# Second-layer attention output boundary: squares taken from PSUM on the scalar engine, post-norm gain folded into the vector evacuation, residual add fused

A Trainium2 kernel in raw Bass, reviewed for correctness before it was run.

## The reference

~~~python
import jax, jax.numpy as jnp
from jax import lax
import numpy as np
D_MODEL = 1024
BATCH = 1
SEQ = 1024
DEPTH = 2
N_MIXERS = 2
N_LAYERS_A = (DEPTH + 1) // 2
N_LAYERS_B = DEPTH // 2
D_FF = 4 * D_MODEL
EPS = 1e-6
CHUNK = 128
A_WIDTH = 2 * D_MODEL
A_GROUPS = 8
A_GROUP_DIM = A_WIDTH // A_GROUPS
B_HEADS = 16
B_HEAD_DIM = D_MODEL // B_HEADS
Q_BLOCK = 128
kernel_name = "hybrid_gmlp_stickbreaking_trunk"
def rms_norm(x, g):
    xf = x.astype(jnp.float32)
    y = xf * lax.rsqrt(jnp.mean(xf * xf, axis=-1, keepdims=True) + EPS)
    return (y * g.astype(jnp.float32)).astype(x.dtype)
def layer_norm(x, g, b):
    xf = x.astype(jnp.float32)
    mu = jnp.mean(xf, axis=-1, keepdims=True)
    xc = xf - mu
    y = xc * lax.rsqrt(jnp.mean(xc * xc, axis=-1, keepdims=True) + EPS)
    return (y * g.astype(jnp.float32) + b.astype(jnp.float32)).astype(x.dtype)
def chunked_gmlp(x, w_in, v_g, v_b, w_s, b_s, w_out):
    bn, s, _ = x.shape
    z = jax.nn.gelu(x @ w_in, approximate=False)
    u, v = jnp.split(z, 2, axis=-1)
    v = layer_norm(v, v_g, v_b)
    nc = s // CHUNK
    v = v.reshape(bn, nc, CHUNK, A_GROUPS, A_GROUP_DIM)
    causal = jnp.tril(jnp.ones((CHUNK, CHUNK), dtype=bool))
    w_causal = jnp.where(causal[None], w_s, jnp.zeros_like(w_s)).astype(v.dtype)
    mixed = jnp.einsum('gts,bcsgd->bctgd', w_causal, v)
    mixed = mixed + b_s.T.astype(v.dtype)[None, None, :, :, None]
    gated = u * mixed.reshape(bn, s, A_WIDTH)
    return gated @ w_out
def stick_breaking_attention(x, w_qkv, w_out):
    bn, s, _ = x.shape
    qkv = (x @ w_qkv).reshape(bn, s, 3, B_HEADS, B_HEAD_DIM)
    q, k, v = qkv[:, :, 0], qkv[:, :, 1], qkv[:, :, 2]
    scale = B_HEAD_DIM ** -0.5
    outs = []
    for blk in range(s // Q_BLOCK):
        q0 = blk * Q_BLOCK
        kv_len = q0 + Q_BLOCK
        qb = q[:, q0:kv_len]
        kb = k[:, :kv_len]
        vb = v[:, :kv_len]
        z = jnp.einsum('bthd,bshd->bhts', qb, kb).astype(jnp.float32) * scale
        t_pos = q0 + jnp.arange(Q_BLOCK)[:, None]
        s_pos = jnp.arange(kv_len)[None, :]
        causal = s_pos < t_pos
        log_keep = jnp.where(causal, jax.nn.log_sigmoid(-z), 0.0)
        survive = lax.cumsum(log_keep, axis=log_keep.ndim - 1, reverse=True) - log_keep
        log_a = jax.nn.log_sigmoid(z) + survive
        a = jnp.where(causal, jnp.exp(log_a), 0.0)
        outs.append(jnp.einsum('bhts,bshd->bthd', a.astype(vb.dtype), vb))
    o = jnp.concatenate(outs, axis=1).reshape(bn, s, D_MODEL)
    return o @ w_out
def squared_relu_mlp(x, w1, w2):
    return jnp.square(jax.nn.relu(x @ w1)) @ w2
def setup_inputs(seed: int = 0) -> dict:
    key = jax.random.key(seed)
    ks = jax.random.split(key, 16)
    f32 = jnp.float32
    def nrm(k, shape, scale):
        return jax.random.normal(k, shape, f32) * scale
    x = jax.random.normal(ks[0], (BATCH, SEQ, D_MODEL), f32)
    norm_mix_pre = 1.0 + nrm(ks[1], (DEPTH, D_MODEL), 0.02)
    norm_mix_post = 1.0 + nrm(ks[2], (DEPTH, D_MODEL), 0.02)
    norm_ffn_pre = 1.0 + nrm(ks[3], (DEPTH, D_MODEL), 0.02)
    norm_ffn_post = 1.0 + nrm(ks[4], (DEPTH, D_MODEL), 0.02)
    a_w_in = nrm(ks[5], (N_LAYERS_A, D_MODEL, 2 * A_WIDTH), D_MODEL ** -0.5)
    a_v_g = 1.0 + nrm(ks[6], (N_LAYERS_A, A_WIDTH), 0.02)
    a_v_b = nrm(ks[7], (N_LAYERS_A, A_WIDTH), 0.02)
    a_w_s = nrm(ks[8], (N_LAYERS_A, A_GROUPS, CHUNK, CHUNK), CHUNK ** -0.5)
    a_b_s = 1.0 + nrm(ks[9], (N_LAYERS_A, A_GROUPS, CHUNK), 0.01)
    a_w_out = nrm(ks[10], (N_LAYERS_A, A_WIDTH, D_MODEL), A_WIDTH ** -0.5)
    b_w_qkv = nrm(ks[11], (N_LAYERS_B, D_MODEL, 3 * D_MODEL), D_MODEL ** -0.5)
    b_w_out = nrm(ks[12], (N_LAYERS_B, D_MODEL, D_MODEL), D_MODEL ** -0.5)
    mlp_w1 = nrm(ks[13], (DEPTH, D_MODEL, D_FF), D_MODEL ** -0.5)
    mlp_w2 = nrm(ks[14], (DEPTH, D_FF, D_MODEL), D_FF ** -0.5)
    return {"x": x, "norm_mix_pre": norm_mix_pre, "norm_mix_post": norm_mix_post,
            "norm_ffn_pre": norm_ffn_pre, "norm_ffn_post": norm_ffn_post,
            "a_w_in": a_w_in, "a_v_g": a_v_g, "a_v_b": a_v_b, "a_w_s": a_w_s,
            "a_b_s": a_b_s, "a_w_out": a_w_out, "b_w_qkv": b_w_qkv, "b_w_out": b_w_out,
            "mlp_w1": mlp_w1, "mlp_w2": mlp_w2}
def reference(x, norm_mix_pre, norm_mix_post, norm_ffn_pre, norm_ffn_post,
              a_w_in, a_v_g, a_v_b, a_w_s, a_b_s, a_w_out,
              b_w_qkv, b_w_out, mlp_w1, mlp_w2):
    for i in range(DEPTH):
        h = rms_norm(x, norm_mix_pre[i])
        j = i // N_MIXERS
        if i % N_MIXERS == 0:
            m = chunked_gmlp(h, a_w_in[j], a_v_g[j], a_v_b[j], a_w_s[j], a_b_s[j], a_w_out[j])
        else:
            m = stick_breaking_attention(h, b_w_qkv[j], b_w_out[j])
        x = x + rms_norm(m, norm_mix_post[i])
        h = rms_norm(x, norm_ffn_pre[i])
        f = squared_relu_mlp(h, mlp_w1[i], mlp_w2[i])
        x = x + rms_norm(f, norm_ffn_post[i])
    return x
_drawn_inputs = setup_inputs
def setup_inputs(seed=0):
    import zlib
    import numpy as np
    out = dict(_drawn_inputs(seed))
    spreads = {}
    factors = {'norm_mix_post': 2.898,
     'norm_ffn_pre': 3.342,
     'norm_ffn_post': 10.38,
     'a_v_g': 33.901,
     'a_v_b': 33.476,
     'a_b_s': 49.698}
    for name, (base, spread) in spreads.items():
        noise = np.random.default_rng([zlib.crc32(name.encode()), seed]).standard_normal(out[name].shape)
        drawn = base * np.exp(spread * noise) if base else spread * noise
        out[name] = __import__('jax').numpy.asarray(drawn.astype(out[name].dtype))
    for name, factor in factors.items():
        out[name] = (out[name] * factor).astype(out[name].dtype)
    return out
~~~

## The kernel before

This version passed the check below.

Parts that the change does not touch are left out, as marked.

~~~python
from contextlib import ExitStack
import concourse.bass as bass
import concourse.mybir as mybir
from concourse.alu_op_type import AluOpType as ALU
F32, F32R, BF16 = mybir.dt.float32, mybir.dt.float32r, mybir.dt.bfloat16
ACT = mybir.ActivationFunctionType
P = 128
D = 1024
TOK = 1024
NT = TOK // P
KT = D // P
FF = 4 * D
AW = 2 * D
GROUPS = 8
UC = 256
US = KT * UC
HALF = 512
HEADS, HD = 16, 64
EPS = 1e-6
SCALE = HD ** -0.5
MASKED = -1.0e30
PASSES = ((0, 0), (0, 1), (1, 0))
CH_A, CH_M = AW // UC, FF // UC
U_V = 0
U_A = U_V + AW // UC
U_V2 = U_A + 2 * CH_A
U_QK = U_V2 + D // UC
U_O = U_QK + 2 * D // UC
U_END = U_O + D // UC
FI_V = 0
FI_A = FI_V + NT * AW // UC
FI_V2 = FI_A + 4 * CH_A
FI_QK = FI_V2 + NT * D // UC
FI_O = FI_QK + 4 * 2 * D // UC
FI_END = FI_O + NT * D // UC
HB = 2 * NT
BI_SET = 0
BI_A = BI_SET + 4
BI_END = BI_A + 4 * CH_A + 16 * (CH_A - 1)
TAIL = BI_A + 20 * (CH_A - 2) + 8
AI_A = 0
# ... lines 42 to 49 left out
UP = up_order()
UP_N = len(UP)
UP_AT = places(UP)
LEAVE = [x for x in UP[:8] if x != (1, 2)] + [(1, 2)] + UP[8:]
COPY_AT = places([x for x in UP if x[1] in (1, 5, 6)])
SUM_AT = places([x for x in LEAVE if x[1] in (3, 2, 7)])
OUT_AT = places([x for x in LEAVE if x[1] in (3, 2, 7, 4)])
COPY_N, SUM_N, OUT_N = len(COPY_AT), len(SUM_AT), len(OUT_AT)
ASUM_AT = places([(c, s) for c, p in UP if p in (4, 7) for s in ((4,) if p == 4 else (3, 1, 2))])
ASUM_N = len(ASUM_AT)
UP_BANK = {0: dict(A=0, B=1, C=5, D=4), 1: dict(A=6, B=7, C=2, D=3)}
CHAIN = {1: "A", 6: "A", 7: "A", 4: "A", 5: "C", 3: "C", 2: "B"}
W_ORDER = (1, 2, 4, 3)
W_OF = {5: 1, 6: 2, 3: 4, 7: 3}
W_SUM_N = 4 * (CH_M - 1)
SLOT = {2: 0, 3: 1, 1: 2, 7: 3, 4: 4, 5: 5, 6: 6}
HALF_T = NT // 2
QUADS = [(p, t) for t in range(HALF_T) for p in (1, 2)]
QUADS += [(p, i) for i in (0, 1) for p in (5, 6, 3, 7, 4)]
QUADS += [(p, i) for p in (5, 6, 3, 7, 4) for i in (2, 3)]
QUAD_AT = places(QUADS)
QUAD_N = len(QUADS)
def quad_bank(q):
    return (2, 3, 0, 1)[q % 4] if q < NT else (2, 3, 4)[(q - NT) % 3]
TAIL_QUADS = {4: (0,), 5: (1, 2), 6: (3,)}
def quad_before(q):
    return max([n for n in range(q) if quad_bank(n) == quad_bank(q)], default=None)
KU = 4
UNITS = CH_M // KU
DOWN_P = (1, 5, 6, 3, 2, 7, 4)
STEPS = 7 * UNITS
# ... lines 81 to 86 left out
DOWN = down_order()
DOWN_N = len(DOWN)
DOWN_AT = places(DOWN)
# ... lines 90 to 94 left out
DOWN_FREE = {0: OUT_AT[(CH_M - 2, 4)] + 1, 1: OUT_AT[(CH_M - 2, 2)] + 1, 2: OUT_AT[(CH_M - 1, 3)] + 1,
# ... lines 96 to 100 left out
O_TURNS = [(2, 0), (2, 1)] + [x for t in range(NT - 2) for x in ((3, t), (2, t + 2))] + [(3, NT - 2), (3, NT - 1)]
O_ORDER = [(u, t) for u in (0, 1) for t in range(NT)] + O_TURNS
O_AT = places(O_ORDER)
O_FREE = FI_O + O_AT[(2, NT - 1)] + 1
def o_bank(u, t):
    return t % 4 if u < 2 else 4 + 2 * (u - 2) + t % 2
def finishes(t):
    after = {0: DOWN_AT[(STEPS - 4, 0)], 1: DOWN_AT[(STEPS - 3, 1)], 2: DOWN_AT[(STEPS - 4, 2)], 3: DOWN_AT[(STEPS - 3, 3)],
             4: DOWN_AT[(STEPS - 2, 0)], 5: DOWN_AT[(STEPS - 1, 1)], 6: DOWN_AT[(STEPS - 2, 2)], 7: DOWN_AT[(STEPS - 1, 3)]}
    return range(after[t], after[t + 1] if t < NT - 1 else DOWN_N)
def wait(eng, sem, value):
    if isinstance(value, int) and value <= 0:
        return
    eng.wait_ge(sem, value)
def post_steps(b, t):
    return (2 * NT + 2) * (b - 1) + 2 * (t + 1) + max(0, t - 5)
def hT_bank(b, t):
    return 4 + 2 * (t % 2) if b else 2
def x_steps(b, t):
    return 6 * (b - 1) + t + 1
def iterate(eng, n, emit):
    emit(0)
    if n > 2:
        with eng.Fori(1, n - 1) as i:
            emit(i)
    if n > 1:
        emit(n - 1)
def mix_item(c):
    return BI_A if isinstance(c, int) and c == 0 else c * 20 + (BI_A - 16)
def s_end(c, bi0, per, extra):
    return bi0 if isinstance(c, int) and c < 0 else c * per + (bi0 + extra + 16)
QP = NT // 2
GH = QP * (QP + 1) // 2
ORDER = (0, 1, 3, 2)
# ... lines 135 to 141 left out
SCORE_BACK = (2, 3, 3, 4, 3, 2, 2, 2)
def build(nc, x, g_mix_pre, g_mix_post, g_ffn_pre, g_ffn_post, w_in, v_g, v_b, w_s, b_s, w_aout,
          w_qkv, w_bout, w1, w2, out):
    ctx = ExitStack()
    with ctx:
        def sem(name):
            return ctx.enter_context(nc.semaphore(name))
# ... lines 149 to 200 left out
        eps = at("eps", [P, 1], F32)
        o_mix = place[0]
        mix_lo = at("mix_lo", [P, 4, P], F32)
        stats = at("stats", [P, NT, AW // UC, 6], F32, o_mix)
        mv = at("mv", [P, NT, 2], F32)
        v_rt = at("v_rt", [P, NT], F32)
        v_rs = at("v_rs", [P, NT], F32)
        vg_c = at("vg_c", [P, AW // P], F32)
        vb_c = at("vb_c", [P, AW // P], F32)
        ss = at("ss", [P, 2, NT], F32)
        rt = at("rt", [P, 2, NT], F32)
        rstd = at("rstd", [P, 2, NT], F32)
        hT2 = [kb("hT2_hi", [P, KT, TOK], F32R, 128), kb("hT2_lo", [P, KT, TOK], F32R, 32)]
        stage_q = kb("stage_q", [P, US], F32, 160)
        wq = [[kb(f"wq{b}_{s}", [P, US], F32R, k + 8 * n) for n, s in enumerate(("hi", "lo"))]
              for b, k in enumerate((168, 0))]
        a_last = [kb("a_last_hi", [P, 2, TOK], F32R, 160), kb("a_last_lo", [P, 2, TOK], F32R, 168)]
        H = [{p: [kb(f"h{layer}_{p}{s}", [P, 4, HALF], F32R, k + 8 * n) for n, s in enumerate(("hi", "lo"))]
              for p, k in zip((1, 5, 6, 3, 2, 7, 4), ks)}
             for layer, ks in enumerate(((168, 0, 16, 32, 48, 96, 112), (168, 0, 16, 32, 96, 48, 112)))]
        W = {p: [kb(f"wu_{p}{s}", [P, 4, P], F32R, 136 + 4 * k + 2 * n) for n, s in enumerate(("hi", "lo"))]
             for k, p in enumerate((1, 2, 5, 6, 3, 7, 4))}
        raw1 = [kb("raw1_0", [P, KT, P], F32, 164), kb("raw1_1", [P, KT, P], F32, 64)]
        S = {1: at("s1", [P, 4, P], F32, o_mix), 2: kb("s2", [P, 4, P], F32, 212), 3: kb("s3", [P, 4, P], F32, 216), 4: kb("s4", [P, 4, P], F32, 214)}
        t2_tmp = [kb(f"t2_tmp{n}", [P, HALF], F32, 208 + 2 * n) for n in range(2)]
# ... lines 226 to 236 left out
        DOWN_W = {1: blk["11"], 5: blk["t"], 6: blk["11"], 3: blk["22"], 2: blk["21"], 7: blk["12"], 4: blk["t"]}
        psum = ctx.enter_context(nc.psum_tensor("psum", [P, 8, HALF], F32))
# ... lines 239 to 242 left out
        xres = [nc.dram_tensor(f"x_res{n}", (TOK, D), F32, kind="Internal").ap() for n in range(3)]
        v_dram = nc.dram_tensor("v_gelu", (AW // UC, P, NT * UC), F32, kind="Internal").ap()
        qk_dram = [nc.dram_tensor(f"qk_{s}", (2 * D, TOK), F32R, kind="Internal").ap() for s in ("hi", "lo")]
        a_dram = nc.dram_tensor("a_forms", (CH_M, P, 7 * HALF), F32, kind="Internal").ap()
        v2_dram = nc.dram_tensor("v_heads", (HEADS // 2, P, NT * 2 * HD), F32, kind="Internal").ap()
# ... lines 248 to 263 left out
        ch_hi = sem("ch_hi")
        ch_lo = sem("ch_lo")
        consts = sem("consts")
        eps_set = sem("eps_set")
        vecs = sem("vecs")
        ws_in = sem("ws_in")
        ws_masked = sem("ws_masked")
        ws_hi = sem("ws_hi")
        x_in = [sem(f"x_in{b}") for b in range(4)]
        g_in = sem("g_in")
        x_out = sem("x_out")
        m_sq = sem("m_sq")
        m_rt = sem("m_rt")
        post = sem("post")
        x_add = sem("x_add")
        x_sq = sem("x_sq")
        x_rt = sem("x_rt")
        pre = sem("pre")
        v_stats = sem("v_stats")
        v_out = [sem(f"v_out{b}") for b in range(2)]
        v_norm = sem("v_norm")
        v_sqrt = sem("v_sqrt")
        v_in = sem("v_in")
        vn_nat = sem("vn_nat")
        vn_hi = sem("vn_hi")
# ... lines 289 to 326 left out
        down_w_hi = sem("down_w_hi")
        down_a_hi = sem("down_a_hi")
        down_w_lo = sem("down_w_lo")
        down_a_lo = sem("down_a_lo")
        down_psum = sem("down_psum")
        down_acc = sem("down_acc")
        block = ctx.enter_context(nc.Block())
        def cols(w, c):
            return w.rearrange("(k p) f -> p k f", p=P)[:, :, bass.ds(c * UC, UC)]
        def rws(w, c):
            return w.rearrange("(r p) n -> p r n", p=P)[:, bass.ds(c * 2, 2), :]
        def x_new(eng, b, t):
            if t < 6:
                eng.wait_ge(x_add, x_steps(b, t))
            else:
                eng.wait_ge(post, post_steps(b, t))
        stage_c = stage[:].rearrange("p (k f) -> p k f", k=KT)
        stage_r = stage[:].rearrange("p (r n) -> p r n", r=2)
        stage_qc = stage_q[:].rearrange("p (k f) -> p k f", k=KT)
        mlp_w1 = [w1[0], w1[1]]
        mlp_w2 = [w2[0], w2[1]]
        def up_raw(c, f):
            return stage_c[:, :, f * P:(f + 1) * P] if c % 2 == 0 else raw1[f][:]
        def up_raw_in(eng, layer, c, f):
            n = layer * (CH_M // 2) + c // 2 + 1
# ... lines 352 to 369 left out
        def before_up(eng, layer):
            if layer == 0:
                eng.wait_ge(back_psum, BI_END)
            else:
                eng.wait_ge(front_psum, FI_END)
        def part(x, n):
            return x[:, n:n + 1, :].rearrange("p o n -> p (o n)")
        @block.sync
        def _(sp):
# ... lines 379 to 381 left out
            def load_x(b, t):
# ... lines 383 to 387 left out
                elif t == 0:
                    wait(sp, pre, 2 * NT * b)
                    wait(sp, x_out, 16 * NT * (b - 1))
                sp.dma_start(xt[t % 4][:], x_from[b][t]).then_inc(x_in[t % 4], 16)
            def load_g(b):
                wait(sp, pre, 2 * NT * min(b, 4))
                if b:
                    g = (g_mix_post, g_ffn_post)[(b - 1) % 2][(b - 1) // 2:(b - 1) // 2 + 1, :]
                    sp.dma_start(gpost[:], g.to_broadcast([P, D])).then_inc(g_in, 16)
                if b < 4:
                    g = (g_mix_pre, g_ffn_pre)[b % 2][b // 2:b // 2 + 1, :]
                    sp.dma_start(gpre[:], g.to_broadcast([P, D])).then_inc(g_in, 16)
            def boundary(b):
                for t in range(NT):
                    if b:
                        x_new(sp, b, t)
                        sp.dma_start(x_to[b][t], xt[t % 4][:]).then_inc(x_out, 16)
                    if t + 4 < NT:
                        load_x(b, t + 4)
# ... lines 407 to 568 left out
            for h in range(2):
                load_qk(h, h)
                load_v(0, h)
            sp.wait_ge(front_psum, FI_O)
            unit(U_O, cols(w_bout, 0), stage_c)
            for b in range(2):
# ... lines 575 to 596 left out
        def _(pool):
# ... lines 598 to 618 left out
            lo(1, 1)
            def add_x(b, t0=0, t1=6):
                for t in range(t0, t1):
                    pool.wait_ge(post, post_steps(b, t))
                    pool.wait_ge(x_in[t % 4], 16 * (2 * b + t // 4 + 1))
                    pool.tensor_tensor(xt[t % 4][:], acc[:, t, :], xt[t % 4][:], ALU.add).then_inc(x_add, 1)
            def lo_units(u0, u1, w=wt, raw=stage):
                with pool.Fori(u0 // 2, u1 // 2) as i:
                    lo(2 * i, 0, w, raw)
                    lo(2 * i + 1, 1, w, raw)
            def w_forms(layer):
# ... lines 630 to 634 left out
                else:
                    pool.wait_ge(down_w_lo, STEPS)
                pool.tensor_tensor(S[1][:], a["12"], a["22"], ALU.add).then_inc(ws_pool, 1)
            def w_forms_next(layer):
                a = {x: up_raw(0, int(x[1]) - 1)[:, 4 * int(x[0]) - 4:4 * int(x[0]), :] for x in ("11", "21")}
# ... lines 640 to 646 left out
            def w_forms_last(b, layer):
                a = {x: up_raw(0, int(x[1]) - 1)[:, 4 * int(x[0]) - 4:4 * int(x[0]), :] for x in ("11", "12")}
                pool.wait_ge(x_sq, NT * (b + 1))
                pool.tensor_tensor(S[3][:], a["11"], a["12"], ALU.subtract).then_inc(ws_pool, 1)
            def up_split(layer, c, p):
# ... lines 652 to 657 left out
                pool.tensor_tensor(h_piece(i, 0), h_piece(i + 4, 0), h_piece(i, 0), ALU.subtract).then_inc(tsum_pool, 1)
                pool.wait_ge(tsum_pool, n + 1)
                pool.tensor_tensor(t2_tmp[i][:], h_piece(i + 4, 1), h_piece(i, 0), ALU.subtract).then_inc(tsum_pool, 1)
            def h_forms_rest(layer, i):
                n = 8 * layer + 4 * i
                q = QUAD_N * layer
                pool.tensor_tensor(h_piece(i + 4, 0), h_piece(i + 4, 1), h_piece(i + 4, 0), ALU.subtract).then_inc(tsum_pool, 1)
                pool.wait_ge(tsum_pool, n + 2)
                pool.wait_ge(quad_psum, q + QUAD_AT[(2, i)] + 1)
                pool.tensor_tensor(h_piece(i, 1), h_piece(i, 1), t2_tmp[i][:], ALU.subtract).then_inc(tsum_pool, 1)
            def mlp_boundary(b, layer):
                w_forms(layer)
                add_x(b, 0, 4)
                w_forms_next(layer)
                add_x(b, 4)
                h_forms(b, layer, 0)
                up_split(layer, 0, 1)
                up_split(layer, 0, 2)
                h_forms_rest(layer, 0)
                h_forms(b, layer, 1)
                up_split(layer, 1, 1)
                up_split(layer, 1, 2)
                h_forms_rest(layer, 1)
                w_forms_last(b, layer)
                for c, p in UP[4:]:
                    up_split(layer, c, p)
                for n in range(STEPS - 1):
# ... lines 685 to 700 left out
            def stick_mult(k, r):
# ... lines 702 to 705 left out
                pool.tensor_tensor(brk[m][e][:, c0:c1], brk[m][e][:, c0:c1], stick[m][e][:, c0 + 1:c1 + 1],
                                   ALU.mult).then_inc(a_done, 1)
            def lo_quarter(n, q):
                c = slice(q * (US // 4), (q + 1) * (US // 4))
# ... lines 710 to 731 left out
        def _(pe):
# ... lines 733 to 789 left out
            ACT_EV, DVE_EV = (act_evac, 0), (dve_evac, FI_V2)
# ... lines 791 to 800 left out
            for t in range(NT):
                n_item(ACT_EV, FI_V + NT + t, t % 4, 1, t, None if t < 4 else 3).then_inc(front_psum, 1)
                if t == 3:
                    pe.wait_ge(ws_masked, 1)
# ... lines 805 to 815 left out
            def n_units(evac, u0, fi0, i, w=wt, h=hT):
                for b in range(2):
                    ready(i * 2 + (u0 + b))
                    for t in range(NT):
                        n_item(evac, i * (2 * NT) + (fi0 + NT * b + t), t % 4, b, t, 3, 0, w, h).then_inc(front_psum, 1)
            with pe.Fori(1, AW // UC // 2) as i:
                n_units(ACT_EV, U_V, FI_V, i)
            def mixing(c, j):
# ... lines 824 to 834 left out
                mm.then_inc(back_psum, 1)
            def up(c, first=False):
                ready(U_A + 2 * c - (0 if first else 1))
                for half in range(2):
                    for f in range(2):
                        j = 2 * half + f
                        wait(pe, ch_lo, c * 4 + (AI_A + j - 3))
                        t_item((act_evac, 0), c * 4 + (FI_A + j), j, 0 if first else 1, f, half).then_inc(front_psum, 1)
                        second = isinstance(c, int) and c == 1
                        for item in (((), (), (0, 1), (2, 3)) if first else ((), (0, 1), (2, 3), ()) if second
# ... lines 845 to 900 left out
                        mm = pe.matmul(psum[:, bank, :], W[p][sw][:, k, :], H[layer][p][sh][:, k, :],
                                       start=(p in (1, 2, 5) and n == 0), stop=(p in (4, 2, 3) and n == 11),
                                       skip_group_check=True)
                        n += 1
                mm.then_inc(up_psum, 1)
            def mlp_up(b, layer):
                pe.wait_ge(quad_lo, QUAD_N * layer + NT)
                up_product(layer, 0, 1)
                if layer == 0:
                    pe.wait_ge(back_evac, BI_END)
                else:
                    pe.wait_ge(dve_evac, FI_END - FI_V2)
                for p in (5, 6, 3):
                    quad(b, layer, p, 0)
                up_product(layer, 0, 2)
                up_product(layer, 1, 1)
                up_product(layer, 1, 2)
                for p, i in QUADS[NT + 3:]:
                    quad(b, layer, p, i)
                for c, p in UP[4:]:
                    if (c, p) == (CH_M - 1, 4):
                        down_product(layer, 0, 0)
                        down_product(layer, 0, 1)
                    if c == 0 and p in (5, 6, 3, 7):
                        pe.wait_ge(quad_lo, QUAD_N * layer + QUAD_AT[(p, 3)] + 1)
# ... lines 926 to 963 left out
            for t in range(NT):
                if t < HALF_T:
                    pe.wait_ge(down_acc, DOWN_AT[(STEPS - 1, t)] + 1)
                pe.wait_ge(hT_done, HB + 2 * t + 2)
                n_item(DVE_EV, FI_V2 + t, t % 4, 0, t, None, t // 4 * UC, wq, hT2).then_inc(front_psum, 1)
                if t in (0, 2, 3):
                    transposes(2, {0: 5, 2: 6, 3: 7}[t])
            ready(U_V2 + 1)
            for t in range(NT):
                n_item(DVE_EV, FI_V2 + NT + t, t % 4, 1, t, 3, 0, wq, hT2).then_inc(front_psum, 1)
            with pe.Fori(1, D // UC // 2) as i:
                n_units(DVE_EV, U_V2, FI_V2, i, wq, hT2)
            with pe.Fori(0, D // UC) as i:
                for b in range(2):
                    ready(i * 2 + (U_QK + b))
                    for j in range(4):
                        t_item(DVE_EV, i * 8 + (FI_QK + 4 * b + j), j, b, j % 2, j // 2, wq, hT2).then_inc(front_psum, 1)
            pe.wait_ge(dve_evac, FI_O - FI_V2)
            def scores(i, k):
                hb, _, _, tb = tile_of(k)
# ... lines 984 to 1049 left out
                values(HEADS // 2 - 1, 2 * QP - 1, g)
            pe.wait_ge(o_split, 2 * HEADS)
            pe.wait_ge(stick_done, HEADS * NT)
            for u, t in O_ORDER:
                if t == 0:
                    ready(U_O + u)
                if u < 2:
                    held = O_AT[(u, t)] - 4
                else:
                    held = O_AT[(u, t - 2)] if t >= 2 else None
                if held is not None and held >= 0:
                    pe.wait_ge(dve_evac, FI_O - FI_V2 + held + 1)
                n_item(None, None, o_bank(u, t), u % 2, t, None).then_inc(front_psum, 1)
                if u == 3 and t in TAIL_QUADS:
                    if t == 4:
                        pe.wait_ge(dve_evac, FI_O - FI_V2 + 2 * NT)
                    for i in TAIL_QUADS[t]:
                        quad(3, 1, 1, i)
                        quad(3, 1, 2, i)
            mlp_up(3, 1)
            mlp_down(1, False)
        @block.scalar
        def _(act):
            def hi(n, b, w=wt, raw=stage):
                act.wait_ge(unit_landed, n * 16 + 16)
                act.activation(w[b][0][:], raw[:], ACT.Copy).then_inc(unit_hi, 1)
            def hi_half(n, h):
                cols_ = slice(h * (US // 2), (h + 1) * (US // 2))
                act.wait_ge(unit_landed, n * 16 + 16)
                ins = act.activation(wt[0][0][:, cols_], stage[:, cols_], ACT.Copy)
                if h:
                    ins.then_inc(unit_hi, 1)
            squares = {"m": 0, "x": 0}
            def square_m(b, t):
                n = NT * (b - 1) + t
                squares["m"] = n + 1
                if b == 3:
                    act.wait_ge(dve_evac, FI_O - FI_V2 + O_AT[(3, t)] + 1)
                elif b == 1:
                    act.wait_ge(back_evac, TAIL + 2 * t + 2)
                else:
                    act.wait_ge(down_acc, DOWN_N * (b // 2 - 1) + finishes(t)[-1] + 1)
                wait(act, m_sq, n)
                act.wait_ge(x_sq, squares["x"])
                act.activation(junk[:], acc[:, t, :], ACT.Square, accum_out=ss[:, 0, t:t + 1]).then_inc(m_sq, 1)
                act.wait_ge(m_sq, n + 1)
                act.activation(rt[:, 0, t:t + 1], ss[:, 0, t:t + 1], ACT.Sqrt, bias=eps[:, 0:1], scale=1.0 / D).then_inc(m_rt, 1)
            def square_x(b, t):
                n = NT * b + t
                squares["x"] = n + 1
                if b:
                    x_new(act, b, t)
                else:
                    act.wait_ge(x_in[t % 4], 16 * (t // 4 + 1))
                wait(act, x_sq, n)
                wait(act, m_sq, squares["m"])
                act.activation(junk[:], xt[t % 4][:], ACT.Square, accum_out=ss[:, 1, t:t + 1]).then_inc(x_sq, 1)
                act.wait_ge(x_sq, n + 1)
                act.activation(rt[:, 1, t:t + 1], ss[:, 1, t:t + 1], ACT.Sqrt, bias=eps[:, 0:1], scale=1.0 / D).then_inc(x_rt, 1)
            def take_hi(b, t):
                for q in range(2):
                    act.wait_ge(hT_psum, HB * (1 if b else 0) + 2 * t + q + 1)
                    act.activation((hT2 if b else hT)[0][:, 4 * q:4 * q + 4, t * P:(t + 1) * P],
                                   psum[:, hT_bank(b, t) + q, :].rearrange("p (k n) -> p k n", k=4),
                                   ACT.Copy).then_inc(front_hi, 1)
            def quad_take(layer, p, i):
                q = QUAD_AT[(p, i)]
                act.wait_ge(quad_psum, QUAD_N * layer + q + 1)
                act.activation(H[layer][p][0][:, :, i * P:(i + 1) * P],
                               psum[:, quad_bank(q), :].rearrange("p (k n) -> p k n", k=4), ACT.Copy).then_inc(quad_hi, 1)
            def up_take(layer, c, p):
                if c:
# ... lines 1122 to 1124 left out
                else:
                    up_raw_in(act, layer, c, 1 if p == 4 else 0)
                act.activation(W[p][0][:], up_src(c, p), ACT.Copy).then_inc(up_hi, 1)
            def boundary(b):
                layer, onward = b // 2 - 1, b < 4
# ... lines 1130 to 1156 left out
                square_m(b, 7)
                if onward:
                    take_hi(b, 4)
                    square_x(b, 6)
                    take_hi(b, 5)
                    square_x(b, 7)
                    take_hi(b, 6)
                    take_hi(b, 7)
                    act.wait_ge(down_psum, DOWN_N)
                    hi(U_V2 + 1, 1, wq, stage_q)
            def boundary_up(b, layer):
                for t in range(NT):
                    square_m(b, t)
                    for i in TAIL_QUADS.get(t, ()):
                        quad_take(layer, 1, i)
                        quad_take(layer, 2, i)
                    if t == NT - 2:
                        if b == 1:
                            act.wait_ge(tail_first, 1)
                        else:
                            act.wait_ge(front_psum, O_FREE)
                        up_take(layer, 0, 1)
                        up_take(layer, 0, 2)
                    if t:
                        square_x(b, t - 1)
# ... lines 1182 to 1193 left out
            def up_copy_out(layer, c, p):
# ... lines 1195 to 1197 left out
                bank = UP_BANK[c % 2][CHAIN[p]]
                act.activation(e_buf[p][:], psum[:, bank, :], ACT.Copy).then_inc(up_copy, 1)
            def up_relu_out(layer, c, p):
                n = OUT_AT[(c, p)]
# ... lines 1202 to 1209 left out
            def down_slot_free(layer, n, ups):
                if n >= 3:
                    act.wait_ge(down_psum, DOWN_N * layer + max(DOWN_AT[(n - 3, tp)] for tp in range(HALF_T)) + 1)
                else:
                    act.wait_ge(up_psum, max(up_ready(layer, CH_M - 1, x) for x in ups))
            def down_take_a(layer, n):
                down_slot_free(layer, n, ((6,), (2, 7), (4,))[min(n, 2)])
                act.wait_ge(a_in[n % 2], 16 * (layer * (STEPS // 2) + n // 2 + 1))
                act.activation(ring_a[n % 3][0][:], a_raw[n % 2][:], ACT.Copy).then_inc(down_a_hi, 1)
            def down_take_w(layer, n):
                v, p = layer * UNITS + n // 7, DOWN_P[n % 7]
# ... lines 1221 to 1225 left out
                src = early["11"] if n == 0 else DOWN_W[p]
                act.activation(ring_w[n % 3][0][:], src[:], ACT.Copy).then_inc(down_w_hi, 1)
            def down_take(layer, n):
                down_take_a(layer, n)
# ... lines 1230 to 1263 left out
            for t in range(NT):
                act.wait_ge(front_psum, FI_V + t + (2 if t % 2 == 0 else 1))
                act.activation(vring[:, 0, t, :], psum[:, 4 + t // 2, (t % 2) * UC:(t % 2 + 1) * UC],
                               ACT.Gelu).then_inc(act_evac, 1)
# ... lines 1268 to 1270 left out
            for t in range(NT):
                act.wait_ge(front_psum, FI_V + NT + t + 1)
                act.activation(vring[:, 1, t, :], psum[:, t % 4, 0:UC], ACT.Gelu).then_inc(act_evac, 1)
                if t == 3:
                    for q in range(2):
                        act.wait_ge(back_psum, q + 1)
                        act.activation(wsT[:, 4 * q:4 * q + 4, 0, :], psum[:, 4 + q, :].rearrange("p (g n) -> p g n", g=4),
                                       ACT.Copy).then_inc(ws_hi, 1)
            hi(U_V + 3, 1)
            act.wait_ge(act_evac, FI_V + 2 * NT)
# ... lines 1281 to 1303 left out
            def gate_chunk(c, ab):
# ... lines 1305 to 1312 left out
                def gated_hi(j):
                    act.wait_ge(back_evac, mix_item(c) + (j + 1))
                    act.wait_ge(back_psum, s_end(c - 2, BI_A, 20, 8))
                    act.activation(a_buf[ab][0][:, j % 2, (j // 2) * HALF:(j // 2 + 1) * HALF], psum[:, j, :],
                                   ACT.Copy).then_inc(ch_hi, 1)
                gelu(0)
                gelu(1)
# ... lines 1320 to 1323 left out
                if last:
                    act.wait_ge(front_psum, FI_A + 4 * CH_A)
                    hi(c * 2 + (U_A + 1), 1)
                gelu(3)
# ... lines 1328 to 1343 left out
            for u in range(D // UC):
                b = u % 2
                act.wait_ge(front_psum, FI_V2 + (u + 1) * NT)
                hi(U_V2 + u + 2, b, wq, stage_q)
                act.wait_ge(dve_evac, (u + 1) * NT)
                for j in range(2):
                    act.dma_start(v2_dram[2 * u + j], v2ring[b][:, j].rearrange("p t s d -> p (t s d)")).then_inc(v2_out[b], 16)
            def qk_step(i, last=False):
                for b in range(2):
# ... lines 1353 to 1355 left out
                    for j in range(4):
                        act.wait_ge(front_psum, i * 8 + (FI_QK + 4 * b + j + 1))
                        act.activation(dst[0][:, j % 2, (j // 2) * HALF:(j // 2 + 1) * HALF], psum[:, j, :],
                                       ACT.Copy).then_inc(front_hi, 1)
                    if not last:
                        hi(i * 2 + (U_QK + b + 2), b, wq, stage_q)
                    act.wait_ge(dve_evac, i * 8 + (FI_QK - FI_V2 + 4 * b + 4))
                    for s in range(2):
                        act.dma_start(qk_dram[s].rearrange("(u p) n -> p u n", p=P)[:, bass.ds(4 * i + 2 * b, 2), :].bitcast(F32),
# ... lines 1365 to 1382 left out
            def keys_in(i, n, g):
# ... lines 1384 to 1386 left out
                act.activation(aT[n % 2][:, g * HALF + c0:(g + 1) * HALF], psum[:, 4 + gi % 2, c0:HALF],
                               ACT.Copy).then_inc(aT_in, 1)
            def out_hi(i, r):
                h2, g = r // 2, r % 2
                half = slice(h2 * HD, (h2 + 1) * HD)
                act.wait_ge(av_done, i * (2 * GH) + groups_before(2 * r + 2))
                act.activation(hT[0][half, bass.ds(i, 1), g * HALF:(g + 1) * HALF], psum[half, 6 + g:7 + g, :],
                               ACT.Copy).then_inc(o_hi, 1)
            def att_step(i):
                first, last = isinstance(i, int) and i == 0, isinstance(i, int) and i == HEADS // 2 - 1
# ... lines 1397 to 1415 left out
                        keys_in(i, n, 2)
                    if more:
                        keep_tile(i, 2 * n + 5)
                    if here > 3:
                        keys_in(i, n, 3)
                    if first and n in (4, 5):
                        hi_half(U_O, n - 4)
                    if last and n == 2 * QP - 1:
                        hi(U_O + 1, 1)
            iterate(act, HEADS // 2, att_step)
            out_hi(HEADS // 2 - 1, 3)
            for u in range(2, D // UC):
                act.wait_ge(front_psum, FI_O + (u - 1) * NT)
                hi(U_O + u, u % 2)
            boundary_up(3, 1)
            mlp(3, 1)
            boundary(4)
        @block.vector
        def _(dve):
            def post_norm(b, t):
                n = NT * (b - 1) + t
                before = post_steps(b, t - 1)
                dve.wait_ge(m_rt, n + 1)
                dve.reciprocal(rstd[:, 0, t:t + 1], rt[:, 0, t:t + 1]).then_inc(post, 1)
                dve.wait_ge(post, before + 1)
                if t == 0:
                    dve.wait_ge(g_in, 16 * (1 + 2 * (b - 1) + 2) if b < 4 else 16 * 8)
                dve.scalar_tensor_tensor(acc[:, t, :], acc[:, t, :], rstd[:, 0, t:t + 1], gpost[:], ALU.mult, ALU.mult).then_inc(post, 1)
                if t >= 6:
                    dve.wait_ge(post, before + 2)
                    dve.wait_ge(x_in[t % 4], 16 * (2 * b + t // 4 + 1))
                    dve.tensor_tensor(xt[t % 4][:], acc[:, t, :], xt[t % 4][:], ALU.add).then_inc(post, 1)
            def pre_norm(b, t):
                n = NT * b + t
                dve.wait_ge(x_rt, n + 1)
                dve.reciprocal(rstd[:, 1, t:t + 1], rt[:, 1, t:t + 1]).then_inc(pre, 1)
                dve.wait_ge(pre, 2 * n + 1)
                if b == 0 and t == 0:
                    dve.wait_ge(g_in, 16)
                dst = acc[:, t, :] if b else h_nat[t % 2][:]
                if b == 0:
                    wait(dve, hT_psum, 2 * t - 2)
                dve.scalar_tensor_tensor(dst, xt[t % 4][:], rstd[:, 1, t:t + 1], gpre[:], ALU.mult, ALU.mult).then_inc(pre, 1)
            hi_count = [0]
            def take_lo(b, t):
# ... lines 1461 to 1809 left out
            for u in range(D // UC):
# ... lines 1811 to 1813 left out
                for t in range(NT):
                    dve.wait_ge(front_psum, FI_V2 + u * NT + t + 1)
                    c0 = t // 4 * UC if u == 0 else 0
                    if u == 0 and t < HALF_T:
                        dve.wait_ge(front_psum, FI_V2 + t + HALF_T + 1)
                    dve.tensor_copy(v2ring[b][:, :, t, :, :],
                                    psum[:, t % 4, c0:c0 + UC].rearrange("p (h s d) -> p h s d", h=2, s=2)).then_inc(dve_evac, 1)
            def qk_lo(i, last=False):
                for b in range(2):
                    buf = a_last if last and b else a_buf[b]
                    for j in range(4):
                        dst = (slice(None), j % 2, slice((j // 2) * HALF, (j // 2 + 1) * HALF))
                        dve.wait_ge(front_hi, i * 8 + (hi_count[0] + 4 * b + j + 1))
                        ins = dve.tensor_tensor(buf[1][dst], psum[:, j, :], buf[0][dst].bitcast(F32), ALU.subtract)
                        ins.then_inc(dve_evac, 1)
            with dve.Fori(0, D // UC - 1) as i:
                qk_lo(i)
# ... lines 1831 to 1842 left out
            def sticks(i, k):
# ... lines 1844 to 1848 left out
                keep = z_of(k)[:, 0:(tb + 1) * P][:, ::-1]
                dve.tensor_tensor_scan(row, keep, unused, 1.0, ALU.mult, ALU.bypass).then_inc(stick_done, 1)
            def out_lo(i, r):
                h2, g = r // 2, r % 2
# ... lines 1853 to 1867 left out
                    out = None if n % 2 == 0 or (first and n == 1) else (i, n // 2 - 1) if n > 1 else (i - 1, 3)
                    for g in range(4):
                        if more and g % 2 == 0:
                            sticks(i, 2 * n + 4 + g // 2)
                    if out:
                        out_lo(*out)
            iterate(dve, HEADS // 2, att_step)
            out_lo(HEADS // 2 - 1, 3)
            def o_part(u, t):
                dve.wait_ge(front_psum, FI_O + O_AT[(u, t)] + 1)
                if u == 0 and t == 0:
                    dve.wait_ge(av_done, GH * HEADS)
                return dve.tensor_copy(acc[:, t, u * UC:(u + 1) * UC], psum[:, o_bank(u, t), 0:UC])
            for u, t in O_ORDER[:2 * NT]:
                o_part(u, t).then_inc(dve_evac, 1)
            def o_finish(t):
                first = O_AT[(3, t - 1)] + 1 if t else 2 * NT
                for u, m in O_ORDER[first:O_AT[(3, t)] + 1]:
                    o_part(u, m).then_inc(dve_evac, 1)
            boundary_up(3, 1, o_finish)
            mlp(3, 1)
            boundary(4)
INPUTS = ["x", "norm_mix_pre", "norm_mix_post", "norm_ffn_pre", "norm_ffn_post", "a_w_in", "a_v_g", "a_v_b",
          "a_w_s", "a_b_s", "a_w_out", "b_w_qkv", "b_w_out", "mlp_w1", "mlp_w2"]
def kernel(**inputs):
# ... lines 1893 to 1897 left out
    for name in INPUTS:
        a = np.ascontiguousarray(inputs[name])
        arrays[name + "_in"] = a
        ap[name] = nc.dram_tensor(name + "_in", a.shape, F32, kind="ExternalInput").ap()
    y = nc.dram_tensor("y_out", (TOK, D), F32, kind="ExternalOutput").ap()
# ... lines 1903 to 1908 left out
~~~

## The change

The change shortens the path from the attention output projection to the second MLP. The scalar engine squares each 256-column projection piece straight from PSUM into `o_ss` and then sums four partial sums per token tile, so it no longer waits for the copy into `acc`. The vector engine multiplies by `gpost` while it evacuates, so the post-norm and the residual add become one `scalar_tensor_tensor` into `xt`. Pool drops its residual adds at this boundary, and the `post` and `x_add` counts are adjusted to match.

~~~diff
--- before.py
+++ after.py
@@ -112,13 +112,15 @@
     if isinstance(value, int) and value <= 0:
         return
     eng.wait_ge(sem, value)
 def post_steps(b, t):
-    return (2 * NT + 2) * (b - 1) + 2 * (t + 1) + max(0, t - 5)
+    if b == 3:
+        return (2 * NT + 2) * 2 + 2 * (t + 1)
+    return (2 * NT + 2) * (b - 1) - (2 if b > 3 else 0) + 2 * (t + 1) + max(0, t - 5)
 def hT_bank(b, t):
     return 4 + 2 * (t % 2) if b else 2
 def x_steps(b, t):
-    return 6 * (b - 1) + t + 1
+    return 6 * (b - (2 if b > 3 else 1)) + t + 1
 def iterate(eng, n, emit):
     emit(0)
     if n > 2:
         with eng.Fori(1, n - 1) as i:
@@ -209,8 +211,10 @@
         vb_c = at("vb_c", [P, AW // P], F32)
         ss = at("ss", [P, 2, NT], F32)
         rt = at("rt", [P, 2, NT], F32)
         rstd = at("rstd", [P, 2, NT], F32)
+        o_ss = at("o_ss", [P, NT, 4], F32)
+        o_ss_in = at("o_ss_in", [P, NT, 4], F32)
         hT2 = [kb("hT2_hi", [P, KT, TOK], F32R, 128), kb("hT2_lo", [P, KT, TOK], F32R, 32)]
         stage_q = kb("stage_q", [P, US], F32, 160)
         wq = [[kb(f"wq{b}_{s}", [P, US], F32R, k + 8 * n) for n, s in enumerate(("hi", "lo"))]
               for b, k in enumerate((168, 0))]
@@ -272,8 +276,9 @@
         x_in = [sem(f"x_in{b}") for b in range(4)]
         g_in = sem("g_in")
         x_out = sem("x_out")
         m_sq = sem("m_sq")
+        o_sq = sem("o_sq")
         m_rt = sem("m_rt")
         post = sem("post")
         x_add = sem("x_add")
         x_sq = sem("x_sq")
@@ -335,9 +340,9 @@
             return w.rearrange("(k p) f -> p k f", p=P)[:, :, bass.ds(c * UC, UC)]
         def rws(w, c):
             return w.rearrange("(r p) n -> p r n", p=P)[:, bass.ds(c * 2, 2), :]
         def x_new(eng, b, t):
-            if t < 6:
+            if t < 6 and b != 3:
                 eng.wait_ge(x_add, x_steps(b, t))
             else:
                 eng.wait_ge(post, post_steps(b, t))
         stage_c = stage[:].rearrange("p (k f) -> p k f", k=KT)
@@ -666,11 +671,13 @@
                 pool.wait_ge(quad_psum, q + QUAD_AT[(2, i)] + 1)
                 pool.tensor_tensor(h_piece(i, 1), h_piece(i, 1), t2_tmp[i][:], ALU.subtract).then_inc(tsum_pool, 1)
             def mlp_boundary(b, layer):
                 w_forms(layer)
-                add_x(b, 0, 4)
+                if b == 1:
+                    add_x(b, 0, 4)
                 w_forms_next(layer)
-                add_x(b, 4)
+                if b == 1:
+                    add_x(b, 4)
                 h_forms(b, layer, 0)
                 up_split(layer, 0, 1)
                 up_split(layer, 0, 2)
                 h_forms_rest(layer, 0)
@@ -909,8 +916,9 @@
                 if layer == 0:
                     pe.wait_ge(back_evac, BI_END)
                 else:
                     pe.wait_ge(dve_evac, FI_END - FI_V2)
+                    pe.wait_ge(o_sq, 4 * NT)
                 for p in (5, 6, 3):
                     quad(b, layer, p, 0)
                 up_product(layer, 0, 2)
                 up_product(layer, 1, 1)
@@ -1058,12 +1066,14 @@
                 else:
                     held = O_AT[(u, t - 2)] if t >= 2 else None
                 if held is not None and held >= 0:
                     pe.wait_ge(dve_evac, FI_O - FI_V2 + held + 1)
+                    pe.wait_ge(o_sq, held + 1)
                 n_item(None, None, o_bank(u, t), u % 2, t, None).then_inc(front_psum, 1)
                 if u == 3 and t in TAIL_QUADS:
                     if t == 4:
                         pe.wait_ge(dve_evac, FI_O - FI_V2 + 2 * NT)
+                        pe.wait_ge(o_sq, 2 * NT)
                     for i in TAIL_QUADS[t]:
                         quad(3, 1, 1, i)
                         quad(3, 1, 2, i)
             mlp_up(3, 1)
@@ -1079,20 +1089,34 @@
                 ins = act.activation(wt[0][0][:, cols_], stage[:, cols_], ACT.Copy)
                 if h:
                     ins.then_inc(unit_hi, 1)
             squares = {"m": 0, "x": 0}
+            def o_square(u, t):
+                n = O_AT[(u, t)]
+                act.wait_ge(front_psum, FI_O + n + 1)
+                if n >= 4:
+                    act.wait_ge(o_sq, n - 3)
+                elif n == 0:
+                    act.wait_ge(x_sq, NT * 3)
+                    act.wait_ge(m_sq, NT * 2)
+                if u >= 2:
+                    act.wait_ge(x_sq, squares["x"])
+                act.activation(junk[:, n % 4 * UC:(n % 4 + 1) * UC], psum[:, o_bank(u, t), 0:UC], ACT.Square,
+                               accum_out=o_ss[:, t, u:u + 1]).then_inc(o_sq, 1)
             def square_m(b, t):
                 n = NT * (b - 1) + t
                 squares["m"] = n + 1
-                if b == 3:
-                    act.wait_ge(dve_evac, FI_O - FI_V2 + O_AT[(3, t)] + 1)
-                elif b == 1:
+                if b == 1:
                     act.wait_ge(back_evac, TAIL + 2 * t + 2)
-                else:
+                elif b != 3:
                     act.wait_ge(down_acc, DOWN_N * (b // 2 - 1) + finishes(t)[-1] + 1)
                 wait(act, m_sq, n)
                 act.wait_ge(x_sq, squares["x"])
-                act.activation(junk[:], acc[:, t, :], ACT.Square, accum_out=ss[:, 0, t:t + 1]).then_inc(m_sq, 1)
+                if b == 3:
+                    act.wait_ge(o_sq, O_AT[(3, t)] + 1)
+                    act.activation(o_ss_in[:, t, :], o_ss[:, t, :], ACT.Copy, accum_out=ss[:, 0, t:t + 1]).then_inc(m_sq, 1)
+                else:
+                    act.activation(junk[:], acc[:, t, :], ACT.Square, accum_out=ss[:, 0, t:t + 1]).then_inc(m_sq, 1)
                 act.wait_ge(m_sq, n + 1)
                 act.activation(rt[:, 0, t:t + 1], ss[:, 0, t:t + 1], ACT.Sqrt, bias=eps[:, 0:1], scale=1.0 / D).then_inc(m_rt, 1)
             def square_x(b, t):
                 n = NT * b + t
@@ -1102,8 +1126,10 @@
                 else:
                     act.wait_ge(x_in[t % 4], 16 * (t // 4 + 1))
                 wait(act, x_sq, n)
                 wait(act, m_sq, squares["m"])
+                if b == 3:
+                    act.wait_ge(o_sq, min(4 * NT, O_AT[(3, min(t + 1, NT - 1))] + 1))
                 act.activation(junk[:], xt[t % 4][:], ACT.Square, accum_out=ss[:, 1, t:t + 1]).then_inc(x_sq, 1)
                 act.wait_ge(x_sq, n + 1)
                 act.activation(rt[:, 1, t:t + 1], ss[:, 1, t:t + 1], ACT.Sqrt, bias=eps[:, 0:1], scale=1.0 / D).then_inc(x_rt, 1)
             def take_hi(b, t):
@@ -1165,8 +1191,12 @@
                     act.wait_ge(down_psum, DOWN_N)
                     hi(U_V2 + 1, 1, wq, stage_q)
             def boundary_up(b, layer):
                 for t in range(NT):
+                    if b == 3:
+                        first = O_AT[(3, t - 1)] + 1 if t else 2 * NT
+                        for u, m in O_ORDER[first:O_AT[(3, t)] + 1]:
+                            o_square(u, m)
                     square_m(b, t)
                     for i in TAIL_QUADS.get(t, ()):
                         quad_take(layer, 1, i)
                         quad_take(layer, 2, i)
@@ -1424,9 +1454,10 @@
                         hi(U_O + 1, 1)
             iterate(act, HEADS // 2, att_step)
             out_hi(HEADS // 2 - 1, 3)
             for u in range(2, D // UC):
-                act.wait_ge(front_psum, FI_O + (u - 1) * NT)
+                for t in range(NT):
+                    o_square(u - 2, t)
                 hi(U_O + u, u % 2)
             boundary_up(3, 1)
             mlp(3, 1)
             boundary(4)
@@ -1439,8 +1470,12 @@
                 dve.reciprocal(rstd[:, 0, t:t + 1], rt[:, 0, t:t + 1]).then_inc(post, 1)
                 dve.wait_ge(post, before + 1)
                 if t == 0:
                     dve.wait_ge(g_in, 16 * (1 + 2 * (b - 1) + 2) if b < 4 else 16 * 8)
+                if b == 3:
+                    dve.wait_ge(x_in[t % 4], 16 * (2 * b + t // 4 + 1))
+                    dve.scalar_tensor_tensor(xt[t % 4][:], acc[:, t, :], rstd[:, 0, t:t + 1], xt[t % 4][:], ALU.mult, ALU.add).then_inc(post, 1)
+                    return
                 dve.scalar_tensor_tensor(acc[:, t, :], acc[:, t, :], rstd[:, 0, t:t + 1], gpost[:], ALU.mult, ALU.mult).then_inc(post, 1)
                 if t >= 6:
                     dve.wait_ge(post, before + 2)
                     dve.wait_ge(x_in[t % 4], 16 * (2 * b + t // 4 + 1))
@@ -1876,9 +1911,11 @@
             def o_part(u, t):
                 dve.wait_ge(front_psum, FI_O + O_AT[(u, t)] + 1)
                 if u == 0 and t == 0:
                     dve.wait_ge(av_done, GH * HEADS)
-                return dve.tensor_copy(acc[:, t, u * UC:(u + 1) * UC], psum[:, o_bank(u, t), 0:UC])
+                    dve.wait_ge(g_in, 16 * 7)
+                c = slice(u * UC, (u + 1) * UC)
+                return dve.tensor_tensor(acc[:, t, c], psum[:, o_bank(u, t), 0:UC], gpost[:, c], ALU.mult)
             for u, t in O_ORDER[:2 * NT]:
                 o_part(u, t).then_inc(dve_evac, 1)
             def o_finish(t):
                 first = O_AT[(3, t - 1)] + 1 if t else 2 * NT
~~~

## The check

The check is the build for the chip, then a run in the instruction-level simulator with its race detector on. The run must end, and the outputs must be finite and agree with the reference within bounds. The ways it can end:

A. it passes
B. a data race: two accesses to the same memory (SBUF, PSUM or DRAM) that nothing orders, a PSUM bank conflict among them
C. a semaphore race: a wait that different increments can meet, or an increment or clear that is not ordered with a wait and can change what the wait sees
D. deadlock or hang: instructions wait on each other for ever, whether the build finds the cycle, the simulator stops, or the run times out
E. NaN or inf turns up in an output or on the way
F. wrong values: finite, but they differ from the reference by more than the check allows
G. a read of memory that was never written or still holds another tile's data, or an access out of bounds
H. the build refuses the kernel: no space, an operand or instruction that the hardware rules do not allow, or a check of the builder such as low-precision accumulation
I. the chip stops the program with an error

## The review, before the run

**Order of the 32 projection pieces.** `O_AT` gives (0,t)=t, (1,t)=8+t, (2,0)=16, (2,1)=17, (3,t)=18+2t up to (3,6)=30, (2,t)=15+2t for t≥2, and (3,7)=31. ACT issues `o_square` in exactly this order: 16 pieces around the two `hi` calls, then 16..18, 19..20, up to 31 inside `boundary_up`.

**Counts.**
- `post`: boundaries 1 and 2 end at 36. Boundary 3 makes two increments per tile and ends at 52. `post_steps(4,-1)` = 54-2 = 52. Good.
- `x_add`: six each at b=1 and b=2. `x_steps(4,0)` = 13. Good. `x_new` sends b=3 to `post`.
- `o_sq` ends at 32, and only ACT increments it.
- `g_in`: 1+2+2+2 = 7 transfers by b=3, matching `16 * 7`.

**PSUM reuse by PE.** `pe.wait_ge(o_sq, held + 1)` stands beside each `dve_evac` wait. The tail quads wait for 16, and `mlp_up` waits for 32 before banks 4, 6 and 7 change use. No write can pass either reader.

**junk.** Piece n reuses the quarter of n-4 after `o_sq >= n-3`. Piece 0 waits for `x_sq` 24 and `m_sq` 16, and pieces with u≥2 wait for the latest `x_sq`. `square_x(3,t)` waits for every square issued so far, and its last call waits for 32. `w_forms_last` therefore stays covered through `x_sq`.

**acc on DVE.** `square_m` no longer waits on `dve_evac`, so that route from `o_part` to `post_norm` is gone. The reciprocal follows `o_part` on the in-order engine and `dve.wait_ge(post, before + 1)` follows it. `hi_half` already relies on a later instruction's increment covering an earlier one. This appears safe.

**Deadlock.** PE piece (3,4) needs `o_sq` for (3,2), which ACT supplies in its trip t=2. The tail quad for tile 0 needs `square_x(3,0)`, issued in trip t=1. Later quads follow the same pattern. One uncertainty remains. DVE now needs `gpost` at the first piece, and the call to `load_g(3)` is not shown. If SP issued it after the last projection weights, the run would stall. Its only shown wait is `pre >= 48`, so an early issue is possible.

**Numerics and operands.** (m·g)·rstd + x equals the reference order up to rounding. The squares come from the finished PSUM sum before the gain, as they must. `o_part` has one PSUM input. `o_ss` is fully written before the Copy with `accum_out`. The two new tiles take 256 bytes per partition, and the remaining space is not visible.

**Least trusted place: two readers of one bank.** ACT runs `act.wait_ge(front_psum, FI_O + n + 1)` and reads `psum[:, o_bank(u, t), 0:UC]`. DVE runs `dve.wait_ge(front_psum, FI_O + O_AT[(u, t)] + 1)` and reads the same range. For piece 0 the increment to `FI_O + 1` meets the `front_psum` condition on both sides, with bank 0 and all 128 partitions in each read. Neither engine waits for the other's `o_sq` or `dve_evac`. This repeats for all 32 pieces.

The Trainium skill's "PSUM — Partial Sum Buffer" says that two engines on the same bank and quadrant collide even when both only read, and that colliding reads return wrong data.

The visible older code orders such pairs. `qk_lo` waits for `front_hi`, and the first V2 pieces wait for the bank's other half to be written. Before the change DVE was the only reader of the projection pieces in these banks.

A detector that requires a write in every conflict would let this through. One that applies the bank rule to any two engines would stop at the first piece. The remedy is to make one reader wait for the other's count on the same piece.

A 0.34, B 0.50, C 0.02, D 0.07, E 0.01, F 0.02, G 0.01, H 0.02, I 0.01

Forecast: B

## The result

The version failed with a data race.

~~~text
PsumBankConflict: PSUM bank conflict (core 0): DVE READ(psum) and the earlier Activation READ(psum) both use PSUM bank 0, partitions 0-31, and nothing orders them: the earlier instruction is Activation instruction #1111 and engine DVE is only synchronized with Activation instructions through #1110. Two engines may not access one 2048-byte PSUM bank within the same 32-partition quadrant at the same time, reads included and whether or not their bytes overlap (here partitions 0-127 on Activation and 0-127 on DVE): the bank is one single-ported RAM per partition and the hardware does not arbitrate. On trn2 the NEFF runs to completion and NRT reports TRAINIUM_NC_ERROR_TYPE_PSUM_COLLISION (NRT_EXEC_COMPLETED_WITH_ERR, code 1004), a colliding read can return corrupted data and a colliding Activation or DVE write is mostly dropped; measured for every pairing of a PE write, an Activation read or write and a DVE read or write in one block, clean across quadrants and across banks. Order the two with a semaphore wait, or put them on different banks. (neuron-cc's scheduler fences such pairs, in a pass concourse does not run; Tile serializes the accesses to each PSUM bank.)
Prior Instruction I-16526 : ACT Activation wait:S[m_sq]>=16 out=[dt.bfloat16@junk_92_set:[[1024, 128], [1, 256]], dt.float32@o_ss_123_set:[[32, 128], [1, 1]]] in=[dt.float32@psum_set:[[4096, 128], [1, 256]], 0, 1, 0] func=ActivationFunctionType.Square  update:S[o_sq]++1
Current Instruction I-20948 : DVE TensorTensor wait:S[g_in]>=112 out=[dt.float32@acc_51_set:[[8192, 128], [1, 256]]] in=[dt.float32@psum_set:[[4096, 128], [1, 256]], dt.float32@gpost_88_set:[[1024, 128], [1, 256]]] op=AluOpType.mult  update:S[dve_evac]++1
~~~

## The repair

A later version passed the same check. Against the failing version:

~~~diff
--- before.py
+++ after.py
@@ -911,19 +911,18 @@
                         n += 1
                 mm.then_inc(up_psum, 1)
             def mlp_up(b, layer):
                 pe.wait_ge(quad_lo, QUAD_N * layer + NT)
                 up_product(layer, 0, 1)
                 if layer == 0:
                     pe.wait_ge(back_evac, BI_END)
                 else:
                     pe.wait_ge(dve_evac, FI_END - FI_V2)
-                    pe.wait_ge(o_sq, 4 * NT)
                 for p in (5, 6, 3):
                     quad(b, layer, p, 0)
                 up_product(layer, 0, 2)
                 up_product(layer, 1, 1)
                 up_product(layer, 1, 2)
                 for p, i in QUADS[NT + 3:]:
                     quad(b, layer, p, i)
                 for c, p in UP[4:]:
                     if (c, p) == (CH_M - 1, 4):
@@ -1061,24 +1060,22 @@
             for u, t in O_ORDER:
                 if t == 0:
                     ready(U_O + u)
                 if u < 2:
                     held = O_AT[(u, t)] - 4
                 else:
                     held = O_AT[(u, t - 2)] if t >= 2 else None
                 if held is not None and held >= 0:
                     pe.wait_ge(dve_evac, FI_O - FI_V2 + held + 1)
-                    pe.wait_ge(o_sq, held + 1)
                 n_item(None, None, o_bank(u, t), u % 2, t, None).then_inc(front_psum, 1)
                 if u == 3 and t in TAIL_QUADS:
                     if t == 4:
                         pe.wait_ge(dve_evac, FI_O - FI_V2 + 2 * NT)
-                        pe.wait_ge(o_sq, 2 * NT)
                     for i in TAIL_QUADS[t]:
                         quad(3, 1, 1, i)
                         quad(3, 1, 2, i)
             mlp_up(3, 1)
             mlp_down(1, False)
         @block.scalar
         def _(act):
             def hi(n, b, w=wt, raw=stage):
                 act.wait_ge(unit_landed, n * 16 + 16)
@@ -1903,19 +1900,19 @@
                     out = None if n % 2 == 0 or (first and n == 1) else (i, n // 2 - 1) if n > 1 else (i - 1, 3)
                     for g in range(4):
                         if more and g % 2 == 0:
                             sticks(i, 2 * n + 4 + g // 2)
                     if out:
                         out_lo(*out)
             iterate(dve, HEADS // 2, att_step)
             out_lo(HEADS // 2 - 1, 3)
             def o_part(u, t):
-                dve.wait_ge(front_psum, FI_O + O_AT[(u, t)] + 1)
+                dve.wait_ge(o_sq, O_AT[(u, t)] + 1)
                 if u == 0 and t == 0:
                     dve.wait_ge(av_done, GH * HEADS)
                     dve.wait_ge(g_in, 16 * 7)
                 c = slice(u * UC, (u + 1) * UC)
                 return dve.tensor_tensor(acc[:, t, c], psum[:, o_bank(u, t), 0:UC], gpost[:, c], ALU.mult)
             for u, t in O_ORDER[:2 * NT]:
                 o_part(u, t).then_inc(dve_evac, 1)
             def o_finish(t):
                 first = O_AT[(3, t - 1)] + 1 if t else 2 * NT
~~~

## Which parts matter

Each of these was run through the same check:

- only the part of the repair at lines 920 to 920 (from `pe.wait_ge(o_sq, 4 * NT)`) of the failing version: failed with a data race, as before
- only the part of the repair at lines 1070 to 1070 (from `pe.wait_ge(o_sq, held + 1)`) of the failing version: failed with a data race, as before
- only the part of the repair at lines 1075 to 1075 (from `pe.wait_ge(o_sq, 2 * NT)`) of the failing version: failed with a data race, as before
- only the part of the repair at lines 1912 to 1912 (from `dve.wait_ge(front_psum, FI_O + O_AT[(u, t)] + 1)`) of the failing version: passed the check

## Why

The two reads that collide are the scalar engine's new square and the vector engine's evacuation of the same projection piece. `o_square` runs `act.wait_ge(front_psum, FI_O + n + 1)` and then reads `psum[:, o_bank(u, t), 0:UC]`. `o_part` runs `dve.wait_ge(front_psum, FI_O + O_AT[(u, t)] + 1)` and then reads the same range. Since `n = O_AT[(u, t)]`, both waits ask for the same value.

The tool's two instructions can be placed. The Activation shows `wait:S[m_sq]>=16`, which is `act.wait_ge(m_sq, NT * 2)` in the `n == 0` branch. The TensorTensor shows `wait:S[g_in]>=112`, which is `dve.wait_ge(g_in, 16 * 7)` under `u == 0 and t == 0`. Both are therefore piece (0,0), and `o_bank(0, 0)` is 0, the bank in the message.

PE finishes the piece and raises `front_psum` to `FI_O + 1`. That releases both engines. Each reads 128 partitions of bank 0, so every quadrant is shared. The vector engine's other waits here, `av_done` and `g_in`, do not wait for this square. The tool states that DVE is synchronized only through Activation #1110, while the square is #1111.

The other waits on `o_sq` do not help. PE's `pe.wait_ge(o_sq, held + 1)` keeps a later write away from an unfinished square. It orders PE after a reader, not one reader after the other. By the shown waits the same gap exists for all 32 pieces, though the tool reported only the first.

Before the change, `square_m(3, t)` waited for `dve_evac` and read `acc` in SBUF. The scalar engine did not read these banks for the sum of squares, so there was no pair to order.

The repair's working line is `dve.wait_ge(o_sq, O_AT[(u, t)] + 1)` in `o_part`. Only `o_square` increments `o_sq`, once per piece, in `O_ORDER`. The value n + 1 therefore means that the square of piece n has completed. The wait on `front_psum` may be dropped, because the square itself waited for `FI_O + n + 1`. This is a cure: the two reads now run one after the other. The run with that line alone passed the check.

The other three parts delete PE's waits on `o_sq`, and each alone failed as before. They have nothing to do with the fault. In the failing version the wait for `held + 1` guards against PE overwriting a bank still being squared, and the wait for `4 * NT` covers pieces 29 to 31, which no `held + 1` reaches. The wait for `2 * NT` at `t == 4` is already implied there, since piece (3,4) has waited for `o_sq` 23. Once each evacuation follows its square, `dve_evac` at a given count implies `o_sq` at that count, so all three are redundant. The full repair passed without them.

The opposite order, with the square waiting for `dve_evac`, would also separate the reads; it is not run. What the serialisation costs in time is not shown.

## On a chip

Yes, it can do harm if the two reads overlap, which a shared release by `front_psum` makes possible. The Trainium skill's "PSUM — Partial Sum Buffer" reports a ScalarE read with a VectorE read of one bank and quadrant raising the collision error on 20 of 20 executes in overlapping streams, with status 1004 and mostly wrong data for colliding readers. This kernel was not run on a chip.

## The review in hindsight

The review was right. The deciding step compared the two release conditions: "For piece 0 the increment to `FI_O + 1` meets the `front_psum` condition on both sides, with bank 0 and all 128 partitions in each read." It then checked that "Neither engine waits for the other's `o_sq` or `dve_evac`" and applied the bank rule to two reads. The tool named exactly that pair, on that piece and bank.

It also kept PE's waits apart from the fault: they protect against overwriting and say nothing about two readers. The runs of single parts agree. Its remedy, making one reader wait for the other's count on the same piece, is the line that passed alone.

The weight left on A rested on whether the detector objects when neither access is a write. The message says "reads included". The doubts about `load_g(3)` and about space for the two new tiles did not show up: the repaired version keeps both and passes.

## What to carry to other kernels

When a change gives a PSUM result a second reader on another engine, check that one reader waits for the other's completion count on the same piece. A shared wait on the producer's semaphore can release both readers at once. A producer that waits for both readers before overwriting does not order the readers with each other. On trn2 a ScalarE read and a VectorE read of one bank and quadrant collide if they overlap in time, so a pair with no write still needs an order.
